# A change to a kernel

A Trainium2 kernel in Tile. Each change is traced through the code before it is run; then its result is given, and at the end why.

## The inputs

From the reference program:

~~~python
D_MODEL = 1024
BATCH = 1
SEQ = 128
DEPTH = 2
DEC_BATCH = 1
DEC_SEQ = 512
PAST_LEN = 128
GRID_W = 64
A_HEADS = 4
A_DH = 64
A_W = A_HEADS * 2 * A_DH
B_HEADS = 8
B_KV = 2
B_DH = 64
B_W = B_HEADS * B_DH
C_GROUPS = 4
C_W = 512
C_GW = C_W // C_GROUPS
POOL_WINDOWS = (2, 4, 8, 16)
A_Q = 2 * A_HEADS * A_DH
A_K = 2 * A_HEADS * A_DH
A_V = A_HEADS * 2 * A_DH
B_Q = B_HEADS * B_DH
B_K = B_KV * B_DH
B_V = B_KV * B_DH
IN_W = A_Q + A_K + A_V + B_Q + B_K + B_V + C_W
D_FF = 2816
Q_BLOCK = 128
ROPE_THETA = 10000.0
ROPE_F = A_DH // 4
EPS = 1e-6
kernel_name = 'hybrid_diffusion_prefix_ctx_step'
_drawn_inputs = setup_inputs
def setup_inputs(seed: int = 0) -> dict:
    key = jax.random.key(seed)
    ks = iter(jax.random.split(key, 48))
    D, L = D_MODEL, DEPTH
    def nrm(shape, scale):
        return scale * jax.random.normal(next(ks), shape, jnp.float32)
    return {
        'x_prompt': nrm((BATCH, SEQ, D), 1.0),
        'x_sample': nrm((DEC_BATCH, DEC_SEQ, D), 1.0),
        'cache_diff_k': nrm((DEC_BATCH, L, PAST_LEN, 2, A_HEADS, A_DH), 1.0),
        'cache_diff_v': nrm((DEC_BATCH, L, PAST_LEN, A_HEADS, 2 * A_DH), 1.0),
        'cache_gqa_k': nrm((DEC_BATCH, L, PAST_LEN, B_KV, B_DH), 1.0),
        'cache_gqa_v': nrm((DEC_BATCH, L, PAST_LEN, B_KV, B_DH), 1.0),
        'c': nrm((DEC_BATCH, D), 1.0),
        'c_ctx': nrm((D,), 1.0),
        'norm1_g': 1.0 + nrm((L, D), 0.1),
        'norm2_g': 1.0 + nrm((L, D), 0.1),
        'w_mod': nrm((L, D, 6 * D), 0.5 * D ** -0.5),
        'b_mod': nrm((L, 6 * D), 0.02),
        'w_in': nrm((L, D, IN_W), D ** -0.5),
        'qn_a': 1.0 + nrm((L, A_DH), 0.1),
        'kn_a': 1.0 + nrm((L, A_DH), 0.1),
        'qn_b': 1.0 + nrm((L, B_DH), 0.1),
        'kn_b': 1.0 + nrm((L, B_DH), 0.1),
        'lam_q1': nrm((L, A_DH), 0.1),
        'lam_k1': nrm((L, A_DH), 0.1),
        'lam_q2': nrm((L, A_DH), 0.1),
        'lam_k2': nrm((L, A_DH), 0.1),
        'subln_g': 1.0 + nrm((L, 2 * A_DH), 0.1),
        'w_pool': nrm((L, C_GROUPS, C_GW, C_GW), C_GW ** -0.5),
        'pool_scale': 1.0 + nrm((L, C_W), 0.1),
        'w_br_a': nrm((L, A_W, D), A_W ** -0.5),
        'w_br_b': nrm((L, B_W, D), B_W ** -0.5),
        'w_br_c': nrm((L, C_W, D), C_W ** -0.5),
        'w_gate': nrm((L, D, 3 * D), D ** -0.5),
        'b_gate': nrm((L, 3 * D), 0.02),
        'w_out': nrm((L, D, D), D ** -0.5),
        'w_up': nrm((L, D, 2 * D_FF), D ** -0.5),
        'conv_w': nrm((L, 3, 2 * D_FF), 3 ** -0.5),
        'conv_b': nrm((L, 2 * D_FF), 0.02),
        'w_down': nrm((L, D_FF, D), D_FF ** -0.5),
    }
def setup_inputs(seed=0):
    import zlib
    import numpy as np
    out = dict(_drawn_inputs(seed))
    spreads = {}
    factors = {'cache_diff_k': 2.849,
     'cache_gqa_k': 8.0,
     'cache_gqa_v': 8.0,
     'qn_a': 6.943,
     'qn_b': 8.0,
     'lam_q1': 8.0,
     'lam_k1': 8.0,
     'lam_q2': 3.58,
     'lam_k2': 8.0,
     'subln_g': 3.492,
     'pool_scale': 2.858,
     'b_gate': 8.0,
     'conv_b': 7.686}
    for name, (base, spread) in spreads.items():
        noise = np.random.default_rng([zlib.crc32(name.encode()), seed]).standard_normal(out[name].shape)
        drawn = base * np.exp(spread * noise) if base else spread * noise
        out[name] = jnp.asarray(drawn.astype(out[name].dtype))
    for name, factor in factors.items():
        out[name] = (out[name] * factor).astype(out[name].dtype)
    return out
~~~

## The kernel

This version passes the check below. Parts that the changes do not touch are left out, as marked.

~~~python
import math
from contextlib import ExitStack
from itertools import chain
import numpy as np
import concourse.bass as bass
import concourse.tile as tile
from concourse import mybir
from concourse._compat import with_exitstack
from concourse.masks import make_identity
F32 = mybir.dt.float32
F32R = mybir.dt.float32r
AF = mybir.ActivationFunctionType
ALU = mybir.AluOpType
AX = mybir.AxisListType
PSUM = bass.MemoryType.PSUM
DRAM = bass.MemoryType.DRAM
P = 128
D = 1024
ND = 8
NP = 128
NS = 512
T = NP + NS
L = 2
F_T = 22
# ... lines 25 to 37 stand in the diff
def _segs(a, b):
    out = []
    if a < NP:
        out.append((a, min(b, NP), 0))
# ... lines 42 to 45 left out
def trunk_kernel(ctx: ExitStack, tc: tile.TileContext, a: dict):
    nc = tc.nc
    dma = nc.sync.dma_start
    vec, act, pool, pe = nc.vector, nc.scalar, nc.gpsimd, nc.tensor
    def tp(name, bufs=1, stack=None, **kw):
        return (stack or ctx).enter_context(
# ... lines 52 to 77 stand in the diff
        dma(v, a["vecs"][l])
# ... lines 79 to 85 stand in the diff
        eng.tensor_tensor(out=lo, in0=x, in1=hi.bitcast(F32), op=ALU.subtract)
    def load_w(src, cols, eng=vec):
        st = wp.tile([P, 1024], F32, tag="st", name="st", bufs=3)
        dma(st[:, :cols], src)
        hi = wp.tile([P, 1024], F32R, tag="wh", name="wh")
        lo = wp.tile([P, 1024], F32R, tag="wl", name="wl")
        split(st[:, :cols], hi[:, :cols], lo[:, :cols], eng)
        return hi, lo
    def mm3(out, sh, sl, mh, ml, start, stop):
        pe.matmul(out, sl, mh, start=start, stop=False)
        pe.matmul(out, sh, ml, start=False, stop=False)
        pe.matmul(out, sh, mh, start=False, stop=stop)
# ... lines 98 to 146 stand in the diff
            out=t, in0=mods[l][:, sc:sc + 8, :], scalar=1.0,
            in1=vecs[l][:, vcol:vcol + 8].unsqueeze(2).to_broadcast([P, 8, 2]), op0=ALU.add, op1=ALU.mult)
        return t
    class Acc:
        def __init__(self, pl, w, eng=pool):
            self.pl, self.w, self.eng, self.acc = pl, w, eng, None
        def add(self, x, last=False):
            sq = self.pl.tile([P, 384], F32, tag="sq", name="sq", bufs=2)
            act.activation(sq[:, :self.w], x, AF.Square)
            if self.acc is None:
                self.acc = self.pl.tile([P, 384], F32, tag="acc", name="acc", bufs=2)
                vec.tensor_copy(self.acc[:, :self.w], sq[:, :self.w])
            else:
                eng = vec if last else self.eng
                eng.tensor_tensor(out=self.acc[:, :self.w], in0=self.acc[:, :self.w], in1=sq[:, :self.w], op=ALU.add)
    def bcast_rstd(pl, sq, w, scale, ps):
        n = (w + P - 1) // P
        st = ps_t.tile([P, 8], F32, tag="p", name="stat")
# ... lines 165 to 170 stand in the diff
        vec.tensor_scalar(out=ms[:, :full], in0=st[:, :full], scalar1=scale, scalar2=EPS, op0=ALU.mult, op1=ALU.add)
        powr(rr[:, :full], ms[:, :full])
        if n > full:
            m = w - full * P
            vec.tensor_scalar(out=ms[:m, full:n], in0=st[:m, full:n], scalar1=scale, scalar2=EPS,
                              op0=ALU.mult, op1=ALU.add)
            pool.tensor_tensor(out=rr[:m, full:n], in0=ms[:m, full:n], in1=mhalf[:m, :1], op=ALU.pow)
        for j in range(n):
            m = min(P, w - j * P)
# ... lines 180 to 209 stand in the diff
            lt = ap.tile([P, 2, 64], F32, tag="sq", name="lt", bufs=4)
            lam2 = small.tile([P, 2], F32, tag="lam2", name="lam2", bufs=1)
            nlam = small.tile([P, 1], F32, tag="nlam", name="nlam", bufs=1)
            vec.tensor_tensor(out=lt[:, 0], in0=rows[:, 4], in1=rows[:, 5], op=ALU.mult)
# ... lines 214 to 219 left out
            for kind in range(2):
                g = small.tile([P, 2, 64], F32, tag=f"gain{kind}", name=f"gain{kind}", bufs=1)
                vec.tensor_scalar_mul(out=g[:, 0], in0=rows[:, 2 * kind], scalar1=0.125)
                vec.tensor_copy(g[:, 1], rows[:, 2 * kind + 1])
                gains.append(g)
            subg = small.tile([P, 1], F32, tag="subg", name="subg", bufs=1)
# ... lines 226 to 233 stand in the diff
                dma(sin, a["sin"])
                vec.tensor_tensor(out=ct, in0=cos.unsqueeze(2).to_broadcast([P, 4, 2, 64]),
                                  in1=g.unsqueeze(1).to_broadcast([P, 4, 2, 64]), op=ALU.mult)
                for h in range(2):
# ... lines 238 to 258 left out
            def unit(kind, idx, tabs, w, out, prefetch):
# ... lines 260 to 298 left out
                for tt in range(5):
# ... lines 300 to 316 left out
                    sq = ap.tile([P, 5, 64], F32, tag="sq", name="sqq", bufs=4)
                    act.activation(sq[:, :nh], qkr, AF.Square)
                    ss = small.tile([P, 8], F32, tag="ss", name="ss")
# ... lines 320 to 325 left out
                    y = ap.tile([P, 5, 64], F32, tag="sq", name="y", bufs=4)
# ... lines 327 to 339 left out
                    else:
                        y2 = ap.tile([P, 5, 64], F32, tag="sq", name="y2", bufs=4)
# ... lines 342 to 351 left out
                        for j in range(2):
                            vec.tensor_tensor(out=dup[:, :nh, j], in0=y[:, :nh],
                                              in1=rr[:, :nh].unsqueeze(2).to_broadcast([P, nh, 64]), op=ALU.mult)
                    late_tr = (dup.rearrange("p h a d -> p h (a d)"), nh, nq, qk, slot)
                transposes(*late_tr)
# ... lines 357 to 370 stand in the diff
                        for j, kk in enumerate((4, 2)):
                            for c in range(2):
                                pe.matmul(ss[:, c, :320], qs, qk[:, kk + i, c * 320:c * 320 + 320],
                                          start=j == 0, stop=j == 1)
                        src, dst = ss[:, :, :320], e.rearrange("p (c n) -> p c n", c=2)
                        vec.tensor_reduce(out=nm[:, i:i + 1], in_=src, axis=AX.XY, op=ALU.max, negate=True)
                    else:
                        for j, kk in enumerate((4, 2)):
                            pe.matmul(ss[:, i, :kn], qs, qk[:, kk + i, k0:k0 + kn], start=j == 0, stop=j == 1)
                        src, dst = ss[:, i, :kn], e[:, :kn]
                        vec.tensor_reduce(out=nm[:, i:i + 1], in_=src, axis=AX.X, op=ALU.max, negate=True)
                    act.activation(dst, src, AF.Exp, bias=nm[:, i:i + 1], accum_out=rs[:, i:i + 1])
                vec.reciprocal(rs, rs)
                vec.tensor_tensor(out=rs[:, 1:2], in0=rs[:, 1:2], in1=nlam, op=ALU.mult)
                vec.tensor_scalar_mul(out=w[:, :kn], in0=w[:, :kn], scalar1=rs[:, 0:1])
                vec.scalar_tensor_tensor(out=w[:, :kn], in0=e1[:, :kn], scalar=rs[:, 1:2], in1=w[:, :kn],
# ... lines 387 to 394 stand in the diff
                    for c in range(2):
                        pe.matmul(ss[:, c, :320], qk[:, h, slot * P:(slot + 1) * P],
                                  qk[:, kk, c * 320:c * 320 + 320], start=j == 0, stop=j == 1)
                vec.tensor_reduce(out=nm[:, 0:1], in_=ss[:, :, :320], axis=AX.XY, op=ALU.max, negate=True)
                act.activation(w.rearrange("p (c n) -> p c n", c=2), ss[:, :, :320], AF.Exp, bias=nm[:, 0:1],
                               accum_out=rs[:, 0:1])
# ... lines 401 to 405 left out
                pl = late.tile([P, 512], F32R, tag="pl", name="pl")
# ... lines 407 to 429 left out
            def tasks_diff(h, qk, vh, vl):
# ... lines 431 to 451 left out
                def x_pair(qp, ws):
# ... lines 453 to 456 left out
                    act.activation(o[:, P + qp * 256:P + (qp + 1) * 256], pv[:, :256], AF.Copy)
                    if qp == 0:
                        return
                    sq = late.tile([P, T], F32, tag="e1", name="sqo", bufs=3)
# ... lines 461 to 467 stand in the diff
                    dma(o_dram[h], o)
                return [(s_ctx, x_ctx)] + [(lambda qp=qp: s_pair(qp), lambda ws, qp=qp: x_pair(qp, ws))
                                           for qp in range(2)]
            def tasks_gqa(gi, qk, v1, v2):
                os = []
                def fold(pv, n, h, dst):
                    tmp = ap.tile([P, 256], F32, tag="fold", name="fold", bufs=1)
                    if h % 2 == 0:
                        act.activation(tmp[:64, :n], pv[64:, :n], AF.Copy)
                        vec.tensor_tensor(out=dst[:64], in0=pv[:64, :n], in1=tmp[:64, :n], op=ALU.add)
                    else:
                        act.activation(tmp[64:, :n], pv[:64, :n], AF.Copy)
# ... lines 480 to 491 stand in the diff
                    w4 = w[:, :512].rearrange("p (h n) -> p h n", h=4)
                    vec.tensor_reduce(out=nm, in_=s4, axis=AX.X, op=ALU.max, negate=True)
                    for h in range(4):
                        act.activation(w4[:, h], s4[:, h], AF.Exp, bias=nm[:, h:h + 1], accum_out=rs[:, h:h + 1])
# ... lines 496 to 541 left out
            def flush():
                while pending:
                    yield from pending.pop()()
# ... lines 545 to 559 left out
            def dense(hi, lo, evac):
                for a0, b0 in CH_A:
                    ps = ps_m.tile([P, 384], F32, tag="mm", name="mmu")
                    for k in range(ND):
                        ks = slice(k * P, (k + 1) * P)
                        mm3(ps[:, :b0 - a0], hi[:, ks], lo[:, ks], hh[:, k, a0:b0], hl[:, k, a0:b0], k == 0, k == 7)
# ... lines 566 to 576 stand in the diff
                for kind, n in items:
                    yield from {"u": in_u, "p": mix, "g": gate}[kind](n)
            def mix(n):
                d = late.tile([P, T], F32, tag="e1", name="d2", bufs=3)
                dma(d, o_dram[8 + n])
                dh = late.tile([P, T], F32R, tag="e1", name="dh", bufs=3)
                dl = late.tile([P, T], F32R, tag="e1", name="dl", bufs=3)
# ... lines 584 to 590 stand in the diff
                    act.activation(o[:, a0:b0], ps[:, :b0 - a0], AF.Copy, scale=vecs[l][:, V_PS + n:V_PS + n + 1])
                    yield 0.45
                dma(o_dram[8 + n], o)
            def in_u(n):
                if True:
                    hi, lo = load_w(a["w_u"][l, n], 1024)
                    wdw = WINDOWS[n]
                    hw = wdw // 2
                    up = late.tile([P, UW], F32, tag="e1", name="up", bufs=3)
# ... lines 600 to 606 left out
                    while step < wdw:
                        nxt = late.tile([P, UW], F32, tag="e1", name="win", bufs=3)
                        m = UW - 2 * step + 1
                        pool.tensor_tensor(out=nxt[:, :m], in0=cur[:, :m], in1=cur[:, step:step + m], op=ALU.add)
                        cur, step = nxt, 2 * step
                    for s0, m in ((U0 - hw, NP), (U1 - hw, NS)):
# ... lines 613 to 625 stand in the diff
                    kind, idx = order[i]
                    u = idx if kind == 0 else 4 + idx
                    weights[i] = [load_w(a["w_unit"][l, u, c], 768) for c in range(4)]
            prefetch(0)
            prev, n_prev, tabs = None, 1.0, {}
            for i, (kind, idx) in enumerate(order):
# ... lines 632 to 635 left out
                items = FILL[i]
                weave(chain(own, fill(items)), 22.0 + 6.5 * len(items), prev, n_prev)
                prev = attend((tasks_diff if kind == 0 else tasks_gqa)(idx, *made))
# ... lines 639 to 647 stand in the diff
            ol = [None] * 4
            def operands():
                for k in range(4):
                    oh[k] = mp.tile([P, T], F32R, tag="oh", name="oh", bufs=4)
                    ol[k] = mp.tile([P, T], F32R, tag="ol", name="ol", bufs=4)
# ... lines 653 to 689 stand in the diff
                                      op=ALU.mult)
                else:
                    vec.tensor_tensor(out=gv, in0=bp[:, :, :320], in1=gv, op=ALU.mult)
                    (pool if bi == 1 else vec).tensor_tensor(out=m32[n], in0=m32[n], in1=gt, op=ALU.add)
        return m32
    def out_phase(l, x, rp, m32, hp, ps_d):
        mh = [hp.tile([P, 8, 320], F32R, tag=f"h{c}", name=f"mh{c}") for c in range(2)]
# ... lines 697 to 710 stand in the diff
                    for k in range(ND):
                        ks = slice(k * P, (k + 1) * P)
                        mm3(ps[:, j, :320], hi[:, ks], lo[:, ks], mh[c][:, k], ml[c][:, k], k == 0, k == 7)
                    for s, e, jj in _segs(a0, b0):
                        vec.scalar_tensor_tensor(out=x[:, n, s:e], in0=ps[:, j, s - a0:e - a0],
                                                 scalar=mods[l][:, 16 + n, jj:jj + 1], in1=x[:, n, s:e],
                                                 op0=ALU.mult, op1=ALU.add)
                    acc.add(x[:, n, a0:b0], n == 7)
            h2h.append(hp.tile([P, 8, 320], F32R, tag=f"h{c}", name=f"h2h{c}"))
# ... lines 720 to 734 stand in the diff
                    mm3(ps[:, c, :320], hi[:, ks], lo[:, ks], h2h[c][:, k], h2l[c][:, k], k == 0, k == 7)
            u = mp.tile([P, T], F32, tag="u", name="u", bufs=2)
            v = mp.tile([P, T], F32, tag="v", name="v", bufs=4)
            cw = [vecs[l][:, V_CW + i * 44 + n:V_CW + i * 44 + n + 1] for i in range(3)]
            act.activation(u.rearrange("p (c n) -> p c n", c=2), ps[:, :, :320], AF.Copy)
            act.activation(v.rearrange("p (c n) -> p c n", c=2), ps[:, :, :320], AF.Identity,
                           bias=vecs[l][:, V_CB + n:V_CB + n + 1], scale=cw[1])
            for s, e in ((0, NP), (NP, T)):
                vec.scalar_tensor_tensor(out=v[:, s + 1:e], in0=u[:, s:e - 1], scalar=cw[0], in1=v[:, s + 1:e],
                                         op0=ALU.mult, op1=ALU.add)
                vec.scalar_tensor_tensor(out=v[:, s:e - 1], in0=u[:, s + 1:e], scalar=cw[2], in1=v[:, s:e - 1],
# ... lines 746 to 751 stand in the diff
        al = mp.tile([P, T], F32R, tag="al", name="al", bufs=8)
        split(va, ah, al)
        return ah, al
# ... lines 755 to 759 left out
    xst = ExitStack()
    xp = tp("xp", 1, xst)
    rp = tp("rp", 2, xst)
    x = xp.tile([P, ND, T], F32, name="x")
    hst = ExitStack()
    hp = tp("h1p", 1, hst, side="right")
    hh = hp.tile([P, ND, T], F32R, name="hh")
# ... lines 767 to 788 stand in the diff
        attention_phase(l, hh, hl)
# ... lines 790 to 803 stand in the diff
            h2h, h2l = out_phase(l, x, rp, m32, hp, ps_d)
# ... lines 805 to 811 stand in the diff
                    for _ in range(3):
                        next(msteps, None)
            for gi, (f0, f1) in enumerate(GROUPS):
                up_to(min(F_T, f1 + 2))
                fs = [ups[f] for f in range(f0, f1)]
                nf = f1 - f0
                last = gi == len(GROUPS) - 1
# ... lines 819 to 825 stand in the diff
                                mm3(ps[:, c, :320], hi[:, ks], lo[:, ks], fs[i][0][:, a0:b0], fs[i][1][:, a0:b0],
                                    i == 0, i == nf - 1)
                        for c, (a0, b0) in enumerate(CH_B):
# ... lines 829 to 831 left out
                if l + 1 < L:
                    hst = ExitStack()
                    hp = tp("h1p", 1, hst, side="right")
                    hh = hp.tile([P, ND, T], F32R, name="hh")
                    hl = hp.tile([P, ND, T], F32R, name="hl")
                    A1 = scale_cols(l + 1, V_N1, 8, "A1")
# ... lines 838 to 844 stand in the diff
                            for i in range(nf):
                                ks = slice(i * P, (i + 1) * P)
                                mm3(ps[:, j, :b0 - a0], hi[:, ks], lo[:, ks], fs[i][0][:, a0:b0],
# ... lines 848 to 858 left out
_OUTS = [
# ... lines 860 to 867 left out
def _constants():
# ... lines 869 to 872 left out
    cos, sin = np.cos(ang), np.sin(ang)
    cos2 = np.concatenate([cos, cos], axis=1)
    sin2 = np.concatenate([-sin, sin], axis=1)
    lay = lambda m: np.ascontiguousarray(m.reshape(4, P, 64).transpose(1, 0, 2)).astype(np.float32)
    edge = np.ones((4, 16), np.float32)
    for g, w in enumerate(WINDOWS):
# ... lines 879 to 896 stand in the diff
        [cols(f["norm1_g"]), cols(f["norm2_g"]), cols(f["b_mod"]), cols(f["b_gate"]),
         cols(f["conv_w"].reshape(L, -1)), cols(f["conv_b"]), cols(f["pool_scale"]), cols(f["subln_g"])], axis=2)
    rows = np.stack([f["qn_a"][:, perm], f["kn_a"][:, perm], f["qn_b"][:, perm], f["kn_b"][:, perm],
                     f["lam_q1"], f["lam_k1"], f["lam_q2"], f["lam_k2"]], axis=1)
    out["rowv"] = np.broadcast_to(rows[:, None], (L, P, 8, 64))
# ... lines 902 to 910 stand in the diff
        c = [256 * aa + h * 64 + perm for aa in range(2)]
        units.append(np.concatenate(c + [512 + v for v in c] + [1024 + h * P + np.arange(P)]))
    for g in range(2):
# ... lines 914 to 920 left out
    br = np.stack([kpn(w, P) for w in brs], axis=1)
# ... lines 922 to 944 left out
    got = {name: r.results[0][f"out_{name}"] for name, _ in _OUTS}
# ... lines 946 to 952 left out
    gv = got["new_gqa_v"][None]
    return tuple(np.ascontiguousarray(v) for v in (y_p, y_s, dk, dv, gk, gv))
~~~

## The check

Each version is built for the chip and then run in the instruction-level simulator with its race detector on. The run must end, and the outputs must be finite and agree with the reference within bounds. A version can fail by a data race, a semaphore race, a deadlock, NaN or inf, wrong values, a read of memory that it has not written, or a refusal by the build. The simulator fills memory that was never written with NaN and refuses most reads of bytes that still belong to an earlier tile. Tile gives a tile its slot at its first write; tiles of one tag take their slots in the order in which the code first writes them, while other ready work may be reordered; a deadlock over slots is found when the kernel is built.

## Change 1, to the kernel above

~~~diff
--- before.py
+++ after.py
@@ -25,13 +25,15 @@
 EPS = 1e-6
 GROUPS = [(0, 6), (6, 12), (12, 17), (17, 22)]
 WINDOWS = (2, 4, 8, 16)
-FILL = [[], [("u", 3)], [("u", 2), ("u", 1), ("u", 0), ("p", 3), ("p", 2)], [("p", 1), ("p", 0), ("g", 0)],
-        [("g", 1)], [("g", 2)], [("g", 3), ("g", 4), ("g", 5)]]
-GATED = sum(kind == "g" for items in FILL for kind, _ in items)
+FILL = [[], [('u', 3), ('u', 2), ('u', 1)], [('u', 0)], [('g', 16), ('g', 17), ('p', 3), ('p', 2)], [('g', 18), ('p', 1), ('p', 0)], [('g', 19)], [('g', 20), ('g', 21)]]
+REST = [("g", 8), ("g", 9)]
+GATED = [n for items in FILL + [REST] for kind, n in items if kind == "g"]
 PAD = 8
 UW = PAD + NP + PAD + NS + PAD
 U0, U1 = PAD, PAD + NP + PAD
 CH_A = [(0, 384), (384, 640)]
+CH_S = [(0, 128), (128, 384), (384, 640)]
+NPOOL, NST, X1, X2 = (0, 1, 2, 4, 5, 6), 15,6,0
 CH_B = [(0, 320), (320, 640)]
 V_N1, V_N2, V_BM, V_BG, V_CW, V_CB, V_PS, V_SL = 0, 8, 16, 64, 88, 220, 264, 268
 NV = 269
@@ -52,26 +54,19 @@
             tc.tile_pool(name=name, bufs=bufs, reuse_waits="tile", **kw))
     const = tp("const")
     small = tp("small", 2)
-    wp = tp("wp", 6)
+    wp = tp("wp", 5)
     dram = (ctx.enter_context(tc.tile_pool(name="dram", bufs=1, space=DRAM)))
     ps_t = tp("ps_t", 2, space=PSUM)
+    ps_a = tp("ps_a", 1, space=PSUM)
+    ps_b = tp("ps_b", 1, space=PSUM)
     ident = const.tile([P, P], F32, name="ident")
     make_identity(nc, ident)
     ones = const.tile([P, P], F32, name="ones")
     vec.memset(ones, 1.0)
     mhalf = const.tile([P, 8], F32, name="mhalf")
     vec.memset(mhalf, -0.5)
-    sel = const.tile([4, 2], F32, name="sel")
-    dma(sel, a["sel"])
     edge = const.tile([P, 4, 16], F32, name="edge")
     dma(edge, a["edge"])
-    cvec = const.tile([P, 8, 2], F32, name="cvec")
-    dma(cvec, a["cond"])
-    csil = const.tile([P, 8, 2], F32, name="csil")
-    act.activation(csil, cvec, AF.Silu)
-    cst = const.tile([P, 8, 4], F32R, name="cst")
-    vec.tensor_copy(cst[:, :, 0:2], csil)
-    vec.tensor_tensor(out=cst[:, :, 2:4], in0=csil, in1=cst[:, :, 0:2].bitcast(F32), op=ALU.subtract)
     vecs, mods = [], []
     for l in range(L):
         v = const.tile([P, NV], F32, name=f"vecs{l}")
@@ -79,7 +74,8 @@
         vecs.append(v)
         mods.append(const.tile([P, 48, 2], F32, name=f"mod{l}"))
     o_dram = dram.tile([12, P, T], F32, name="o_dram")
-    g_dram = dram.tile([8, P, T], F32, name="g_dram")
+    g_dram = dram.tile([24, P, T], F32, name="g_dram")
+    cs_dram = dram.tile([1, 2, 1024], F32, name="cs_dram")
     x_dram = dram.tile([P, ND, T], F32, name="x_dram")
     def split(x, hi, lo, eng=vec):
         act.activation(hi, x, AF.Copy)
@@ -98,49 +94,31 @@
     def powr(out, x):
         n = x.shape[1]
         pool.tensor_tensor(out=out, in0=x, in1=mhalf[:, :n], op=ALU.pow)
-    def modulation(l, chunks):
-        for n in chunks:
-            ps = ps_t.tile([P, 512], F32, tag="p", name="mod_ps")
-            for q in range(4):
-                hi, lo = load_w(a["w_mod"][n - 2, q], 1024)
-                for kk in range(2):
-                    k = 2 * q + kk
-                    pe.matmul(ps[:4], cst[:, k], hi[:, kk * 512:(kk + 1) * 512], start=k == 0, stop=False)
-                    pe.matmul(ps[:4], cst[:, k], lo[:, kk * 512:(kk + 1) * 512], start=False, stop=k == 7)
-                if q < 3:
-                    yield
-            rows = wp.tile([P, 1024], F32, tag="st", name="rows", bufs=3)[:4, :512]
-            act.activation(rows, ps[:4], AF.Copy)
-            pc = ps_t.tile([P, 8], F32, tag="p", name="mod_pc")
-            for j in range(4):
-                pe.matmul(pc[:, 2 * j:2 * j + 2], rows[:, j * P:(j + 1) * P], sel, start=True, stop=True)
-            vec.tensor_tensor(
-                out=mods[l][:, 4 * n:4 * n + 4, :], in0=pc.rearrange("p (j c) -> p j c", c=2),
-                in1=vecs[l][:, V_BM + 4 * n:V_BM + 4 * n + 4].unsqueeze(2).to_broadcast([P, 4, 2]), op=ALU.add)
-    def mod_steps(l, groups, rp):
+    after = [None]
+    def paced(dst, src):
+        if after[0] is not None:
+            pool.tensor_copy(dst[:, 0:1], after[0])
+        dma(dst, src)
+    def mod_steps(l, groups, rp, cs, nst=2, npr=1, on_pool=range(8)):
         for g in groups:
-            accs = [rp.tile([P, 1024], F32, tag="ma", name=f"ma{j}", bufs=2) for j in range(2)]
-            for k in range(ND):
-                st = rp.tile([P, 1024], F32, tag="stm", name="stm", bufs=2)
-                dma(st, a["w_modk"][l, g, k])
-                for j, eng in ((1, vec), (0, pool)):
-                    if k == 0:
-                        eng.tensor_scalar_mul(out=accs[j], in0=st, scalar1=csil[:, k, j:j + 1])
-                    elif j == 1:
-                        vec.scalar_tensor_tensor(out=accs[j], in0=st, scalar=csil[:, k, j:j + 1], in1=accs[j],
-                                                 op0=ALU.mult, op1=ALU.add)
+            got = small.tile([P, 8, 2], F32, tag="got", name="got")
+            for m in range(8):
+                st = rp.tile([P, 1024], F32, tag="stm", name="stm", bufs=nst)
+                paced(st, a["w_mod"][l, 8 * g + m])
+                for j in range(2):
+                    col = got[:, m, j:j + 1]
+                    if j == 0 and m in on_pool:
+                        pr = rp.tile([P, 1024], F32, tag="pr", name="pr", bufs=npr)
+                        pool.tensor_tensor(out=pr, in0=st, in1=cs[:, j], op=ALU.mult)
+                        act.activation(pr, pr, AF.Copy, accum_out=col)
                     else:
-                        act.mul(st, st, csil[:, k, j:j + 1])
-                        pool.tensor_tensor(out=accs[j], in0=accs[j], in1=st, op=ALU.add)
+                        junk = rp.tile([P, 1024], mybir.dt.bfloat16, tag="junk", name="junk", bufs=1)
+                        vec.scalar_tensor_tensor(out=junk, in0=st, scalar=1.0, in1=cs[:, j], op0=ALU.mult,
+                                                 op1=ALU.mult, accum_out=col)
                 yield
-            pc = ps_t.tile([P, 8, 2], F32, tag="p", name="mod_pc")
-            for j in range(2):
-                for m in range(8):
-                    pe.matmul(pc[:, m, j:j + 1], accs[j][:, m * P:(m + 1) * P], ones[:, 0:1], start=True, stop=True)
-            vec.tensor_tensor(
-                out=mods[l][:, 8 * g:8 * g + 8, :], in0=pc,
-                in1=vecs[l][:, V_BM + 8 * g:V_BM + 8 * g + 8].unsqueeze(2).to_broadcast([P, 8, 2]), op=ALU.add)
-            yield
+            vec.tensor_tensor(out=mods[l][:, 8 * g:8 * g + 8], in0=got,
+                              in1=vecs[l][:, V_BM + 8 * g:V_BM + 8 * g + 8].unsqueeze(2).to_broadcast([P, 8, 2]),
+                              op=ALU.add)
     def scale_cols(l, vcol, sc, name):
         t = small.tile([P, 8, 2], F32, tag=name, name=name, bufs=1)
         vec.scalar_tensor_tensor(
@@ -165,6 +143,9 @@
         for j in range(n):
             m = min(P, w - j * P)
             pe.matmul(st[:m, j:j + 1], sq[:, j * P:j * P + m], ones[:, 0:1], start=True, stop=True)
+        rstd_bcast(pl, st, w, scale, ps)
+    def rstd_bcast(pl, st, w, scale, ps):
+        n = (w + P - 1) // P
         ms = small.tile([P, 8], F32, tag="ms", name="ms")
         rr = small.tile([P, 8], F32, tag="rr", name="rr")
         full = w // P
@@ -180,30 +161,37 @@
             dg = pl.tile([P, P], F32, tag="dg", name="dg", bufs=2)
             vec.tensor_scalar_mul(out=dg[:m, :m], in0=ident[:m, :m], scalar1=rr[:m, j:j + 1])
             pe.matmul(ps[:, j * P:j * P + m], ones[:m, :], dg[:m, :m], start=True, stop=True)
-    def modulate(pl, x, bc, A, B, k, a0, b0, hi, lo):
-        w = b0 - a0
-        t = pl.tile([P, 384], F32, tag="ht", name="ht", bufs=2)
+    def modulate(pl, x, bc, A, B, a0, b0, hi, lo):
         for s, e, j in _segs(a0, b0):
-            vec.scalar_tensor_tensor(out=t[:, s - a0:e - a0], in0=x[:, k, s:e], scalar=A[:, k, j:j + 1],
-                                     in1=bc[:, s - a0:e - a0], op0=ALU.mult, op1=ALU.mult)
-            act.activation(hi[:, s - a0:e - a0], t[:, s - a0:e - a0], AF.Identity, bias=B[:, k, j:j + 1])
-            vec.scalar_tensor_tensor(out=lo[:, s - a0:e - a0], in0=t[:, s - a0:e - a0], scalar=B[:, k, j:j + 1],
-                                     in1=hi[:, s - a0:e - a0].bitcast(F32), op0=ALU.add, op1=ALU.subtract)
+            r = slice(s - a0, e - a0)
+            for k in range(ND):
+                t = pl.tile([P, 384], F32, tag="ht", name="ht", bufs=2)[:, :e - s]
+                vec.scalar_tensor_tensor(out=t, in0=x[:, k, s:e], scalar=A[:, k, j:j + 1], in1=bc[:, r],
+                                         op0=ALU.mult, op1=ALU.mult)
+                act.activation(hi[:, k, r], t, AF.Identity, bias=B[:, k, j:j + 1])
+                vec.scalar_tensor_tensor(out=lo[:, k, r], in0=t, scalar=B[:, k, j:j + 1],
+                                         in1=hi[:, k, r].bitcast(F32), op0=ALU.add, op1=ALU.subtract)
+    turn = [0]
+    class Wide:
+        def __init__(self, pools):
+            self.pools = pools
+        def tile(self, name):
+            turn[0] += 1
+            return self.pools[turn[0] % len(self.pools)].tile([P, 2, 512], F32, tag="d", name=name)
     def open_dense(stack):
-        return tp("ps_d", 3, stack, space=PSUM)
+        return Wide([ps_a, ps_b, tp("ps_c", 1, stack, space=PSUM)])
     def rms1_chunk(l, c, rp, x, hh, hl, ps_d, acc, A):
         a0, b0 = CH_A[c]
         bc = ps_t.tile([P, 512], F32, tag="p", name="bc1")
         bcast_rstd(rp, acc.acc, b0 - a0, 1.0 / D, bc)
         B = mods[l][:, 0:8, :]
-        for k in range(ND):
-            modulate(rp, x, bc, A, B, k, a0, b0, hh[:, k, a0:b0], hl[:, k, a0:b0])
+        modulate(rp, x, bc, A, B, a0, b0, hh[:, :, a0:b0], hl[:, :, a0:b0])
     def attention_phase(l, hh, hl):
         lam_init = 0.8 - 0.6 * math.exp(-0.3 * l)
         with ExitStack() as st:
             late = tp("late", 2, st)
             ap = tp("att", 2, st)
-            ps_s = tp("ps_s", 2, st, space=PSUM)
+            ps_s = Wide([ps_a, ps_b])
             ps_m = tp("ps_m", 1, st, space=PSUM)
             rows = ap.tile([P, 8, 64], F32, tag="dup", name="rowv")
             dma(rows, a["rowv"][l])
@@ -226,8 +214,8 @@
             vec.tensor_scalar_mul(out=subg, in0=vecs[l][:, V_SL:V_SL + 1], scalar1=1.0 - lam_init)
             def tables(kind):
                 g = gains[kind]
-                ct = ap.tile([P, 4, 2, 64], F32, tag="ct", name="ct", bufs=1)
-                sn = ap.tile([P, 4, 2, 64], F32, tag="sn", name="sn", bufs=1)
+                ct = ap.tile([P, 4, 2, 64], F32, tag="ct", name="ct", bufs=2)
+                sn = ap.tile([P, 4, 2, 64], F32, tag="sn", name="sn", bufs=2)
                 cos = ap.tile([P, 4, 64], F32, tag="sq", name="cos", bufs=4)
                 sin = ap.tile([P, 4, 64], F32, tag="sq", name="sin", bufs=4)
                 dma(cos, a["cos"])
@@ -357,14 +345,14 @@
                 yield 0.5
             def softmax_diff(qk, slot, k0, kn):
                 two = kn > 512
-                ss = ps_s.tile([P, 2, 512], F32, tag="s", name="sc")
-                w = late.tile([P, T], F32, tag="w", name="w", bufs=4)
+                ss = ps_s.tile("sc")
+                w = late.tile([P, T], F32, tag="w", name="w", bufs=5)
                 e1 = late.tile([P, T], F32, tag="e1", name="e1", bufs=3)
                 nm = small.tile([P, 2], F32, tag="nm", name="nm", bufs=4)
                 rs = small.tile([P, 2], F32, tag="rs", name="rs", bufs=4)
                 for i in range(2):
                     if two and i:
-                        ss = ps_s.tile([P, 2, 512], F32, tag="s", name="sc")
+                        ss = ps_s.tile("sc")
                     e = w if i == 0 else e1
                     qs = qk[:, i, slot * P:(slot + 1) * P]
                     if two:
@@ -387,8 +375,8 @@
                                          op0=ALU.mult, op1=ALU.add)
                 return w
             def softmax_gqa(qk, h, slot):
-                ss = ps_s.tile([P, 2, 512], F32, tag="s", name="sc")
-                w = late.tile([P, T], F32, tag="w", name="w", bufs=4)
+                ss = ps_s.tile("sc")
+                w = late.tile([P, T], F32, tag="w", name="w", bufs=5)
                 nm = small.tile([P, 2], F32, tag="nm", name="nm", bufs=4)
                 rs = small.tile([P, 2], F32, tag="rs", name="rs", bufs=4)
                 for j, kk in enumerate((5, 4)):
@@ -461,7 +449,7 @@
                     act.activation(sq, o, AF.Square)
                     for a0, b0 in ((0, 512), (512, 640)):
                         bc = ps_m.tile([P, 512], F32, tag="pv", name="bco")
-                        bcast_rstd(ap, sq[:, a0:b0], b0 - a0, 1.0 / P, bc)
+                        bcast_rstd(late, sq[:, a0:b0], b0 - a0, 1.0 / P, bc)
                         vec.scalar_tensor_tensor(out=o[:, a0:b0], in0=o[:, a0:b0], scalar=subg,
                                                  in1=bc[:, :b0 - a0], op0=ALU.mult, op1=ALU.mult)
                         yield 1.0
@@ -480,12 +468,12 @@
                         vec.tensor_tensor(out=dst[64:], in0=pv[64:, :n], in1=tmp[64:, :n], op=ALU.add)
                 def s_ctx():
                     os.extend(late.tile([P, T], F32, tag="o", name=f"ob{j}") for j in range(2))
-                    ss = ps_s.tile([P, 2, 512], F32, tag="s", name="sc")
+                    ss = ps_s.tile("sc")
                     for h in range(4):
                         for j, kk in enumerate((5, 4)):
                             pe.matmul(ss[:, 0, h * P:(h + 1) * P], qk[:, h, 640:768], qk[:, kk, 640:768],
                                       start=j == 0, stop=j == 1)
-                    w = late.tile([P, T], F32, tag="w", name="w", bufs=4)
+                    w = late.tile([P, T], F32, tag="w", name="w", bufs=5)
                     nm = small.tile([P, 4], F32, tag="nmp", name="nmp")
                     rs = small.tile([P, 4], F32, tag="rsp", name="rsp")
                     s4 = ss[:, 0].rearrange("p (h n) -> p h n", h=4)
@@ -566,11 +554,11 @@
                         yield 0.41
                     evac(ps, a0, b0)
             def gate(n):
-                hi, lo = load_w(a["w_gate"][l, 16 + n], 1024)
-                z = late.tile([P, T], F32, tag="o", name="z")
+                hi, lo = load_w(a["w_gate"][l, n], 1024)
+                z = late.tile([P, T], F32, tag="f", name="z", bufs=1)
                 def evac(ps, a0, b0):
                     act.activation(z[:, a0:b0], ps[:, :b0 - a0], AF.Identity,
-                                   bias=vecs[l][:, V_BG + 16 + n:V_BG + 17 + n])
+                                   bias=vecs[l][:, V_BG + n:V_BG + n + 1])
                 yield from dense(hi, lo, evac)
                 dma(g_dram[n], z)
             def fill(items):
@@ -584,7 +572,7 @@
                 split(d, dh, dl)
                 hi, lo = load_w(a["w_pool"][l][:, n * P:(n + 1) * P], P)
                 yield 0.1
-                o = late.tile([P, T], F32, tag="o", name="oc")
+                o = late.tile([P, T], F32, tag="f", name="oc", bufs=1)
                 for a0, b0 in CH_A:
                     ps = ps_m.tile([P, 384], F32, tag="mm", name="poolp")
                     mm3(ps[:, :b0 - a0], hi[:, :P], lo[:, :P], dh[:, a0:b0], dl[:, a0:b0], True, True)
@@ -613,13 +601,13 @@
                         for ss, es in ((s0, 0), (s0 + m - 8, 8)):
                             vec.tensor_tensor(out=cur[:, ss:ss + 8], in0=cur[:, ss:ss + 8],
                                               in1=edge[:, n, es:es + 8], op=ALU.mult)
-                    d = late.tile([P, T], F32, tag="o", name="d")
+                    d = late.tile([P, T], F32, tag="f", name="d", bufs=1)
                     for ub, o0, m in ((U0, 0, NP), (U1, NP, NS)):
                         vec.scalar_tensor_tensor(out=d[:, o0:o0 + m], in0=cur[:, ub - hw:ub - hw + m],
                                                  scalar=1.0 / wdw, in1=up[:, ub:ub + m],
                                                  op0=ALU.mult, op1=ALU.subtract)
                     dma(o_dram[8 + n], d)
-            order = [(1, 0), (1, 1), (0, 0), (0, 1), (0, 2), (0, 3)]
+            order = [(1, 0), (0, 0), (1, 1), (0, 1), (0, 2), (0, 3)]
             weights = {}
             def prefetch(i):
                 if i < len(order):
@@ -639,9 +627,9 @@
                 n_prev = 11.0 if kind == 0 else 27.0
             items = FILL[len(order)]
             weave(fill(items), 6.5 * len(items), prev, n_prev)
-            for _ in flush():
+            for _ in chain(flush(), fill(REST)):
                 pass
-    def merge_phase(l, x, rp, hh, hl, mp, ps_d, msteps):
+    def merge_phase(l, x, cs, hh, hl, mp, ps_d, msteps):
         m32 = [None] * 8
         for bi, br in enumerate((2, 1, 0)):
             oh = [None] * 4
@@ -653,37 +641,51 @@
                     st = mp.tile([P, T], F32, tag="so", name="so", bufs=3)
                     dma(st, o_dram[4 * br + k])
                     split(st, oh[k], ol[k])
-            wb = None
-            for n in range(8):
-                early = br == 2 and n < GATED
+            def gate(n):
+                gt = mp.tile([P, T], F32, tag="gt", name="gt", bufs=3)
+                if br * 8 + n in GATED:
+                    dma(gt, g_dram[br * 8 + n])
+                    act.activation(gt, gt, AF.Sigmoid)
+                    return gt
+                gh, gl = load_w(a["w_gate"][l, br * 8 + n], 1024)
+                gp = ps_d.tile("gp")
+                for k in range(ND):
+                    ks = slice(k * P, (k + 1) * P)
+                    for c, (a0, b0) in enumerate(CH_B):
+                        mm3(gp[:, c, :320], gh[:, ks], gl[:, ks], hh[:, k, a0:b0], hl[:, k, a0:b0],
+                            k == 0, k == 7)
+                act.activation(gt.rearrange("p (c n) -> p c n", c=2), gp[:, :, :320], AF.Sigmoid,
+                               bias=vecs[l][:, V_BG + br * 8 + n:V_BG + br * 8 + n + 1])
+                return gt
+            order = sorted(range(8), key=lambda n: br == 2 and br * 8 + n in GATED)
+            wb, gts = None, {}
+            for i, n in enumerate(order):
+                early = br * 8 + n in GATED
+                for m in order[i:i + 2]:
+                    if m not in gts:
+                        gts[m] = gate(m)
+                gt = gts[n]
+                gv = gt.rearrange("p (c n) -> p c n", c=2)
                 if n % 2 == 0:
                     wb = load_w(a["w_br"][l, br, n // 2], 1024)
-                gt = mp.tile([P, T], F32, tag="gt", name="gt", bufs=3)
-                gv = gt.rearrange("p (c n) -> p c n", c=2)
-                if early:
-                    dma(gt, g_dram[n])
-                    act.activation(gt, gt, AF.Sigmoid)
-                else:
-                    gh, gl = load_w(a["w_gate"][l, br * 8 + n], 1024)
-                    gp = ps_d.tile([P, 2, 512], F32, tag="d", name="gp")
-                    for k in range(ND):
-                        ks = slice(k * P, (k + 1) * P)
-                        for c, (a0, b0) in enumerate(CH_B):
-                            mm3(gp[:, c, :320], gh[:, ks], gl[:, ks], hh[:, k, a0:b0], hl[:, k, a0:b0],
-                                k == 0, k == 7)
-                    act.activation(gv, gp[:, :, :320], AF.Sigmoid,
-                                   bias=vecs[l][:, V_BG + br * 8 + n:V_BG + br * 8 + n + 1])
-                if n == 0:
+                if i == 0:
                     operands()
-                bp = ps_d.tile([P, 2, 512], F32, tag="d", name="bp")
+                bp = ps_d.tile("bp")
                 for k in range(4):
                     ks = slice(((n % 2) * 4 + k) * P, ((n % 2) * 4 + k + 1) * P)
                     for c, (a0, b0) in enumerate(CH_B):
                         mm3(bp[:, c, :320], wb[0][:, ks], wb[1][:, ks], oh[k][:, a0:b0], ol[k][:, a0:b0],
                             k == 0, k == 3)
-                if msteps and not early:
-                    next(msteps, None)
-                    next(msteps, None)
+                after[0] = gt[:, 0:1]
+                if bi > 0:
+                    if bi == 1:
+                        if l + 1 < L and n == 0:
+                            paced(cs[:, 0], cs_dram[:, 0].to_broadcast([P, 1024]))
+                            paced(cs[:, 1], cs_dram[:, 1].to_broadcast([P, 1024]))
+                        paced(x[:, n], (a["x"] if l == 0 else x_dram)[:, n])
+                    if bi == 1 or n < 4:
+                        next(msteps, None)
+                        next(msteps, None)
                 if bi == 0:
                     m32[n] = mp.tile([P, T], F32, tag="m32", name="m32", bufs=8)
                     vec.tensor_tensor(out=m32[n].rearrange("p (c n) -> p c n", c=2), in0=bp[:, :, :320], in1=gv,
@@ -697,14 +699,14 @@
         ml = [hp.tile([P, 8, 320], F32R, tag=f"l{c}", name=f"ml{c}") for c in range(2)]
         for c, (a0, b0) in enumerate(CH_B):
             for n in range(8):
-                split(m32[n][:, a0:b0], mh[c][:, n], ml[c][:, n])
+                split(m32[n][:, a0:b0], mh[c][:, n], ml[c][:, n], (vec, pool)[c])
         A2 = scale_cols(l, V_N2, 32, "A2")
         B2 = mods[l][:, 24:32, :]
         h2h, h2l = [], []
         for c, (a0, b0) in enumerate(CH_B):
             acc = Acc(rp, 320)
             for n0 in range(0, 8, 2):
-                ps = ps_d.tile([P, 2, 512], F32, tag="d", name="wo")
+                ps = ps_d.tile("wo")
                 for j in range(2):
                     n = n0 + j
                     hi, lo = load_w(a["w_out"][l, n], 1024)
@@ -720,15 +722,14 @@
             h2l.append(hp.tile([P, 8, 320], F32R, tag=f"l{c}", name=f"h2l{c}"))
             bc = ps_t.tile([P, 512], F32, tag="p", name="bc2")
             bcast_rstd(rp, acc.acc, 320, 1.0 / D, bc)
-            for k in range(ND):
-                modulate(rp, x, bc, A2, B2, k, a0, b0, h2h[c][:, k], h2l[c][:, k])
+            modulate(rp, x, bc, A2, B2, a0, b0, h2h[c], h2l[c])
         return h2h, h2l
     def mlp_up(l, f, h2h, h2l, mp, ps_d):
         vs = []
         for part in range(2):
             n = part * F_T + f
             hi, lo = load_w(a["w_up"][l, n], 1024)
-            ps = ps_d.tile([P, 2, 512], F32, tag="d", name="up")
+            ps = ps_d.tile("up")
             for c in range(2):
                 for k in range(ND):
                     ks = slice(k * P, (k + 1) * P)
@@ -746,6 +747,7 @@
                                          op0=ALU.mult, op1=ALU.add)
             vs.append(v)
         va, vg = vs
+        after[0] = vg[:, 0:1]
         act.activation(va, va, AF.Silu)
         vec.tensor_tensor(out=va, in0=va, in1=vg, op=ALU.mult)
         ah = mp.tile([P, T], F32R, tag="ah", name="ah", bufs=8)
@@ -767,22 +769,55 @@
     hl = hp.tile([P, ND, T], F32R, name="hl")
     dst = ExitStack()
     ps_d = open_dense(dst)
-    scales, shifts = modulation(0, (2, 3)), mod_steps(0, (0,), rp)
-    accs, bcs = [], []
-    for i in range(9):
-        if i in (2, 4):
-            a0, b0 = CH_A[i // 2 - 1]
-            dma(x[:, :, a0:b0], a["x"][:, :, a0:b0])
-        next(scales, None)
-        next(shifts, None)
-    for a0, b0 in CH_A:
-        acc = Acc(rp, b0 - a0, pool if a0 else vec)
+    sst = ExitStack()
+    sp = tp("start", 1, sst)
+    cs = sp.tile([P, 2, 1024], F32, tag="cs", name="cs", bufs=1)
+    dma(cs[:, 0], a["cond"][:, 0].to_broadcast([P, 1024]))
+    row = sp.tile([1, 1024], F32, tag="pr", name="row", bufs=2)
+    dma(row, a["cond"][:, 1])
+    act.activation(cs[:, 0], cs[:, 0], AF.Silu)
+    act.activation(row, row, AF.Silu)
+    for c in range(2):
+        ps = ps_d.tile("csp")
+        cw = slice(c * 512, (c + 1) * 512)
+        pe.matmul(ps[:, 0], ones[:1, :], row[:, cw], start=True, stop=True)
+        act.activation(cs[:, 1, cw], ps[:, 0], AF.Copy)
+    dma(cs_dram, cs[0:1])
+    msteps = mod_steps(0, (1, 0), sp, cs, NST, 2, NPOOL)
+    def rstd0(a0, b0):
+        st = ps_t.tile([P, 8], F32, tag="p", name="stat")
+        for j in range((b0 - a0) // P):
+            xt = x[:, :, a0 + j * P:a0 + (j + 1) * P]
+            sq = sp.tile([P, ND, P], F32, tag="sq", name="sq8", bufs=1)
+            dma(xt, a["x"][:, :, a0 + j * P:a0 + (j + 1) * P])
+            act.activation(sq, xt, AF.Square)
+            for k in range(ND):
+                pe.matmul(st[:, j:j + 1], sq[:, k], ones[:, 0:1], start=k == 0, stop=k == ND - 1)
+        bc = ps_t.tile([P, 512], F32, tag="p", name="bc0")
+        rstd_bcast(rp, st, b0 - a0, 1.0 / D, bc)
+        return bc
+    def h0(a0, b0):
         for k in range(ND):
-            acc.add(x[:, k, a0:b0])
-        accs.append(acc)
+            t = rp.tile([P, 384], F32, tag="ht", name="ht", bufs=2)[:, :b0 - a0]
+            xs, hi = x[:, k, a0:b0], hh[:, k, a0:b0]
+            act.activation(hi, xs, AF.Identity, bias=mods[0][:, k, 0:1], scale=A1[:, k, 0:1])
+            vec.tensor_scalar(out=t, in0=xs, scalar1=A1[:, k, 0:1], scalar2=mods[0][:, k, 0:1],
+                              op0=ALU.mult, op1=ALU.add)
+            vec.tensor_tensor(out=hl[:, k, a0:b0], in0=t, in1=hi.bitcast(F32), op=ALU.subtract)
+    for i in range(18):
+        if i == X1:
+            bc = rstd0(0, P)
+            vec.tensor_tensor(out=x[:, :, 0:P], in0=x[:, :, 0:P],
+                              in1=bc[:, :P].unsqueeze(1).to_broadcast([P, ND, P]), op=ALU.mult)
+        next(msteps, None)
     A1 = scale_cols(0, V_N1, 8, "A1")
-    for c in range(2):
-        rms1_chunk(0, c, rp, x, hh, hl, ps_d, accs[c], A1)
+    bc = rstd0(*CH_S[1]) if X2 else None
+    h0(0, P)
+    for a0, b0 in CH_S[1:]:
+        bc = bc or rstd0(a0, b0)
+        modulate(rp, x, bc, A1, mods[0][:, 0:8], a0, b0, hh[:, :, a0:b0], hl[:, :, a0:b0])
+        bc = None
+    sst.close()
     for l in range(L):
         dst.close()
         xst.close()
@@ -790,14 +825,17 @@
         xst = ExitStack()
         xp = tp("xp", 1, xst)
         rp = tp("rp", 2, xst)
+        modp = tp("modp", 1, xst)
         x = xp.tile([P, ND, T], F32, name="x")
         dst = ExitStack()
         ps_d = open_dense(dst)
         with ExitStack() as ms:
             mp = tp("mg", 1, ms)
-            for c, (a0, b0) in enumerate(CH_B):
-                dma(x[:, :, a0:b0], (a["x"] if l == 0 else x_dram)[:, :, a0:b0])
-            m32 = merge_phase(l, x, rp, hh, hl, mp, ps_d, mod_steps(0, range(2, 6), rp) if l == 0 else None)
+            msteps = iter(())
+            if l + 1 < L:
+                cs = modp.tile([P, 2, 1024], F32, tag="cs", name="cs", bufs=1)
+                msteps = mod_steps(0, range(2, 6), modp, cs)
+            m32 = merge_phase(l, x, cs, hh, hl, mp, ps_d, msteps)
             hst.close()
             hst = ExitStack()
             hp = tp("h2p", 1, hst, side="right")
@@ -805,7 +843,8 @@
         with ExitStack() as ms:
             mp = tp("mlp", 1, ms)
             ups = {}
-            msteps = mod_steps(l + 1, range(6), rp) if l + 1 < L else iter(())
+            if l + 1 < L:
+                msteps = chain(msteps, mod_steps(l + 1, range(6), modp, cs))
             def up_to(f):
                 for i in range(len(ups), f):
                     ups[i] = mlp_up(l, i, h2h, h2l, mp, ps_d)
@@ -819,7 +858,7 @@
                 if not last:
                     for n in range(8):
                         hi, lo = load_w(a["w_down"][l, n, :, f0 * P:f1 * P], nf * P)
-                        ps = ps_d.tile([P, 2, 512], F32, tag="d", name="dn")
+                        ps = ps_d.tile("dn")
                         for c, (a0, b0) in enumerate(CH_B):
                             for i in range(nf):
                                 ks = slice(i * P, (i + 1) * P)
@@ -838,7 +877,7 @@
                 for c, (a0, b0) in enumerate(CH_A):
                     acc = Acc(rp, b0 - a0)
                     for n0 in range(0, 8, 2):
-                        ps = ps_d.tile([P, 2, 512], F32, tag="d", name="dl")
+                        ps = ps_d.tile("dl")
                         for j in range(2):
                             n = n0 + j
                             hi, lo = load_w(a["w_down"][l, n, :, f0 * P:f1 * P], nf * P)
@@ -879,18 +918,15 @@
         for i in range(8):
             edge[g, i] = w / min(w, i + w // 2)
             edge[g, 8 + i] = w / min(w, 8 - i + w // 2)
-    sel = np.zeros((4, 2), np.float32)
-    for i in range(4):
-        sel[i, i % 2] = 1.0
-    return {"cos": lay(cos2), "sin": lay(sin2), "edge": np.ascontiguousarray(np.broadcast_to(edge, (P, 4, 16))),
-            "sel": sel}
+    return {"cos": lay(cos2), "sin": lay(sin2), "edge": np.ascontiguousarray(np.broadcast_to(edge, (P, 4, 16)))}
 def _layout(i):
     f = {k: np.asarray(v) for k, v in i.items()}
     perm = _perm()
     out = _constants()
     x = np.concatenate([f["x_prompt"][0], f["x_sample"][0]], axis=0)
     out["x"] = x.T.reshape(ND, P, T).transpose(1, 0, 2)
-    out["cond"] = np.stack([f["c_ctx"], f["c"][0]], axis=-1).reshape(ND, P, 2).transpose(1, 0, 2)
+    cond = np.stack([f["c_ctx"], f["c"][0]])
+    out["cond"] = cond[None]
     def cols(v):
         return v.reshape(v.shape[0], -1, P).transpose(0, 2, 1)
     out["vecs"] = np.concatenate(
@@ -902,9 +938,7 @@
     def kpn(w, n):
         l, k, m = w.shape
         return w.reshape(l, k // P, P, m // n, n).transpose(0, 3, 2, 1, 4).reshape(l, m // n, P, -1)
-    w_mod = f["w_mod"][0, :, 1024:2048].reshape(4, 2, P, 2, 512).transpose(3, 0, 2, 1, 4)
-    out["w_mod"] = w_mod.reshape(2, 4, P, 1024)
-    out["w_modk"] = f["w_mod"].reshape(L, ND, P, 6, 1024).transpose(0, 3, 1, 2, 4)
+    out["w_mod"] = f["w_mod"].transpose(0, 2, 1).reshape(L, 48, P, D)
     w_in = f["w_in"]
     units = []
     for h in range(4):
~~~

### Trace

1. Hunks in order.
- Constants: new `FILL`, `REST`, `GATED` as a list of gate ids, and `CH_S`, `NPOOL`, `NST`, `X1`, `X2`.
- Pools: `wp` goes from 6 to 5 buffers. `ps_a` and `ps_b` are permanent PSUM pools. `sel`, `cvec`, `csil` and `cst` are removed. `g_dram` grows to 24 rows and `cs_dram` is new.
- `modulation` is removed. `mod_steps` is rewritten around products with `cs`, collected in `got`, and `paced` loads are added.
- `bcast_rstd` is split in two, `modulate` loops over k inside, and `Wide` rotates PSUM pools.
- Attention: tags `ct`, `sn`, `w` and `f`, the unit order, and `REST` gates run after `flush()`.
- Merge: gates are looked up one ahead, x is loaded through `paced`, and there are new `next(msteps)` counts.
- Out and MLP: `ps_d.tile(name)`, and `after[0]` set from `vg`.
- Start: new `cs` build, `rstd0`, `h0`, 18 steps. Main loop: `modp` and chained `msteps`.
- Host layout: `cond` and `w_mod` are transposed.

2. PSUM banks. `ps_t` holds 2 banks of tag "p". `[P, 2, 512]` F32 is 4 KiB, so 2 banks each for `ps_a` and `ps_b`. In dense phases `ps_c` adds 2, giving 8. In attention `ps_m` has tags "pv" and "mm", one bank each in the printed lines, again 8. This is exactly the limit and fits.

3. `Wide` rotation. Could two live tiles need one pool? `softmax_diff` finishes with the first `ss` before its second score tile is needed by the same code order. In merge, `gp` is consumed by the Sigmoid and `bp` by the multiply. Each reader comes before a later tile of its pool in code order, so releases arrive.

4. Start, `cs`. Row 0 of `cond` is broadcast by DMA and passed through Silu. Row 1 goes through `row`, then `ones[:1, :]` as stationary and `row[:, cw]` as moving operand, K=1, N=512: one bank. `act.activation(cs[:, 1, cw], ps[:, 0], AF.Copy)` writes both halves for c=0,1. All of `cs` is written before `mod_steps` reads it.

5. Start, step count. `mod_steps(0, (1, 0), ...)`: the `yield` stands inside `for m in range(8)`, and the `mods` write follows the m loop with no yield after it. Call 1 does m=0 of group 1. Call 8 does m=7 and stops at the yield. Call 9 writes `mods[0][:, 8:16]` and does m=0 of group 0. Call 16 does m=7 of group 0. Call 17 writes `mods[0][:, 0:8]` and ends. `range(18)` gives 18 calls, so both groups are in place when `scale_cols(0, V_N1, 8, "A1")` and `h0` read them.

6. Start, sums. In `rstd0` each column j opens and closes over k=0..7 before column j+1 opens. A later `start` clears bits of the bank but not data, as the Trainium skill's PSUM page states, and the earlier column is already complete. `X2` is 0, so `bc` is None, and the loop over `CH_S[1:]` calls `rstd0` for 128..384 and 384..640. Column 0..128 was loaded at i=6.

7. Gates. `GATED` is [16, 17, 18, 19, 20, 21, 8, 9]. Each id is written by `dma(g_dram[n], z)` in `gate`, from `FILL` or `REST`. Merge reads `g_dram[br * 8 + n]` for the same ids only. For br=2 the order is 6, 7, 0..5, so the first entry is even and `wb` is set before use. Lookahead keeps the current and next `gt`, within 3 buffers.

8. `paced`. Its pool copy reads `after[0]`, set to `gt[:, 0:1]` just before in merge, and to `vg[:, 0:1]` in `mlp_up`. In the MLP, the printed `next(msteps, None)` follows each `mlp_up`, so the handle there is a `vg`. The start runs with None. No closed pool's tile is read.

9. `cs` of merge. It is loaded at bi=1, n=0 ahead of the first `next`, from `cs_dram` written at the start. The read has its writer in code order.

10. Merge step count, l=0. `msteps = mod_steps(0, range(2, 6), modp, cs)`: groups 2, 3, 4, 5. Calls happen under `if bi > 0:` and `if bi == 1 or n < 4:`, two each. bi=0 gives none. bi=1 gives 8 × 2 = 16. bi=2 (br=0, order 0..7) gives n=0,1,2,3, so 8. The total is 24.

11. What do 24 calls complete? Call 8 ends m=7 of group 2. Call 9 writes `mods[0][:, 16:24]` and starts group 3. Call 17 writes `mods[0][:, 24:32]` and starts group 4. Call 24 does m=7 of group 4 and stops at the `yield`. The write of `mods[0][:, 32:40]` needs call 25.

12. Does call 25 come before the reader? After `merge_phase` come `hst.close()`, a new `hp`, then `out_phase`. There, after the splits, `A2 = scale_cols(l, V_N2, 32, "A2")` reads `in0=mods[l][:, sc:sc + 8, :]` with sc=32, that is columns 32:40. No `next(msteps` stands between. The next caller is the `for _ in range(3)` loop in the MLP, after `out_phase` has been written. Tile orders accesses from the code's order, so the later write waits for this read and cannot serve it.

13. Is there another writer of those columns? The removed `modulation(0, (2, 3))` wrote chunks 8:16 only, and the old `mod_steps` had an extra yield after its write; neither remains. `mods` tiles live in `const` and get no memset in the printed lines. At l=0, columns 32:40 are untouched at the read, while 0:32 are written. `B2` (24:32) and the out-projection gate (16:24) are ready; only the scale is not.

14. Layer 1: the chain of group 5 and `mod_steps(1, range(6))` needs about 57 calls from the remainder, and 22 × 3 = 66 are made. That part closes.

15. Weighing. The missing 25th call is certain on every schedule: `scale_cols` for A2 in layer 0 reads eight columns of `mods[0]` that nothing has written. Those bytes hold the fill NaN, which would go into `A2` and `h2h` if the read were let through. The earliest event is the read of never-written memory, with NaN as its consequence. The forecast is a failure as an unwritten read, with the NaN label as the nearest alternative.

Verdict before the run: it reads memory that it has not written, or goes out of bounds (chance of passing: 4 in 100).

### Result

The version read memory that it had not written, or went out of bounds.

~~~text
RuntimeError: Attempt to read data for sbuf tensor mod0_88 (id: 11) accessed memory that's uninitialized
~~~

## Trying a fix

Steps 10 to 13 found it. The message's `mod0` is the tile `mods[0]`; 88 and id 11 are its suffix and identifier, not columns. The 24 calls leave columns 32:40 unwritten when `A2` reads them. Call 25 must stand before `out_phase`; placing it after `merge_phase` keeps the pacing inside that phase.

~~~diff
--- before.py
+++ after.py
@@ -837,4 +837,5 @@
                 msteps = mod_steps(0, range(2, 6), modp, cs)
             m32 = merge_phase(l, x, cs, hh, hl, mp, ps_d, msteps)
+            next(msteps, None)
             hst.close()
             hst = ExitStack()
~~~

Call 25 writes `mods[0][:, 32:40]` before `scale_cols` reads it, then starts group 5 with m=0. Its `paced` copy reads the last `gt` while `mp` is still open, and no pool grows. In layer 1 the iterator is empty. The 66 MLP calls still cover the remainder. The remaining risk is a value or race fault that the unwritten read hid, since the run stopped in layer 0; that is possible but less likely. Chance of passing: 83 in 100.

The patched version passed the check.

The run confirms that call 25 supplies columns 32:40 before `out_phase`; it was the simulator's run, not a chip's. The patch cures the fault. It gives up only a little of the pacing: group 5's first `m` moves from the MLP to the end of the merge. The count stays exact, with no spare call before `A2`. No other printed place falls short: the start makes 18 calls where 17 are needed.

## Why change 1 failed

The rule is that no version may read memory that it has not written; it comes from the check. Before the change each group wrote its columns ahead of a ninth `yield`, and the merge made 4 + 16 + 16 = 36 calls for 4 × 9 = 36 steps, so every group was complete before `out_phase`. The change cut the calls to 24, one short of the write of columns 32:40. The removed ninth `yield` is not what made them short: with it kept and the write ahead of it, that write would have needed call 27. A chip would be harmed too (not run): `A2` would be built from whatever those bytes held.

The trace in hindsight. The forecast before the first run was right, and its cause stands after both runs. Steps 10 to 13 decided it, and they hold. The first result settled the missing write alone. The patched version passed with the pool rotation and the paced loads in place, so no second fault was hidden behind it in this check.

To carry over. When a change alters how many `next` calls step a generator, or where its yields stand around its writes, count which call performs each group's write and compare it with the calls made before that group's first reader.
